# A change to a kernel

A Trainium2 kernel in raw Bass. Each change is traced through the code before it is run; then its result is given, and at the end why.

## The inputs

From the reference program:

~~~python
D_MODEL = 1024
BATCH = 1
SEQ = 256
DEPTH = 2
HEAD_DIM = 64
ROT_DIM = HEAD_DIM // 4
ROPE_THETA = 500000.0
A_HEADS = D_MODEL // HEAD_DIM
A_KV_HEADS = 4
A_GROUP = A_HEADS // A_KV_HEADS
CMP_BLOCK = 32
CMP_STRIDE = 16
CMP_HID = 256
SLC_BLOCK = 64
N_SEL = 16
NSA_WIN = 512
Q_BLOCK = 128
A_Q = A_HEADS * HEAD_DIM
A_KV = A_KV_HEADS * HEAD_DIM
A_SPLITS = tuple(A_Q + i * A_KV for i in range(7))
A_IN = A_Q + 6 * A_KV + 3 * A_HEADS
B_HEADS = D_MODEL // HEAD_DIM
B_KV_HEADS = 2
B_GROUP = B_HEADS // B_KV_HEADS
SWA_WIN = 128
SWA_BLOCK = 128
B_Q = B_HEADS * HEAD_DIM
B_KV = B_KV_HEADS * HEAD_DIM
D_FF = 2816
N_EXPERTS = 8
TOP_K = 2
D_FF_EXPERT = 3584
MOE_BLOCK = 128
N_A_LAYERS = DEPTH // 2
N_B_LAYERS = DEPTH - N_A_LAYERS
N_DENSE = (DEPTH + 1) // 2
N_MOE = DEPTH // 2
ALPHA = (2 * DEPTH) ** 0.25
BETA = (8 * DEPTH) ** -0.25
LN_EPS = 1e-5
NEG = -1e30
FORCE = 1e9
kernel_name = "yoco_nsa_swa_sink_moe_deepnorm"
_drawn_inputs = setup_inputs
def setup_inputs(seed: int = 0) -> dict:
    key = jax.random.key(seed)
    ks = jax.random.split(key, 20)
    f32 = jnp.float32
    nrm = lambda k, shape, s: jax.random.normal(k, shape, f32) * s
    return {
        "x": nrm(ks[0], (BATCH, SEQ, D_MODEL), 1.0),
        "positions": jnp.arange(SEQ, dtype=jnp.int32)[None, :] + jax.random.randint(ks[1], (BATCH, 1), 0, 4096, dtype=jnp.int32),
        "w_in_a": nrm(ks[2], (N_A_LAYERS, D_MODEL, A_IN), D_MODEL ** -0.5),
        "w_out_a": nrm(ks[3], (N_A_LAYERS, A_Q, D_MODEL), BETA * A_Q ** -0.5),
        "cmp_pos": nrm(ks[4], (N_A_LAYERS, 2, CMP_BLOCK, HEAD_DIM), 0.1),
        "cmp_w1": nrm(ks[5], (N_A_LAYERS, 2, CMP_BLOCK * HEAD_DIM, CMP_HID), (CMP_BLOCK * HEAD_DIM) ** -0.5),
        "cmp_w2": nrm(ks[6], (N_A_LAYERS, 2, CMP_HID, HEAD_DIM), CMP_HID ** -0.5),
        "w_kv_shared": nrm(ks[7], (D_MODEL, 2 * B_KV), D_MODEL ** -0.5),
        "w_q_b": nrm(ks[8], (N_B_LAYERS, D_MODEL, B_Q), D_MODEL ** -0.5),
        "w_out_b": nrm(ks[9], (N_B_LAYERS, B_Q, D_MODEL), BETA * B_Q ** -0.5),
        "sinks_b": nrm(ks[10], (N_B_LAYERS, B_HEADS), 0.5),
        "ln_g": 1.0 + nrm(ks[11], (DEPTH, 2, D_MODEL), 0.02),
        "ln_b": nrm(ks[12], (DEPTH, 2, D_MODEL), 0.02),
        "dense_w_in": nrm(ks[13], (N_DENSE, D_MODEL, 2 * D_FF), D_MODEL ** -0.5),
        "dense_w_out": nrm(ks[14], (N_DENSE, D_FF, D_MODEL), BETA * D_FF ** -0.5),
        "moe_router": nrm(ks[15], (N_MOE, D_MODEL, N_EXPERTS), D_MODEL ** -0.5),
        "moe_w_in": nrm(ks[16], (N_MOE, N_EXPERTS, D_MODEL, 2 * D_FF_EXPERT), D_MODEL ** -0.5),
        "moe_w_out": nrm(ks[17], (N_MOE, N_EXPERTS, D_FF_EXPERT, D_MODEL), BETA * D_FF_EXPERT ** -0.5),
    }
def setup_inputs(seed=0):
    import zlib
    import numpy as np
    out = dict(_drawn_inputs(seed))
    spreads = {}
    factors = {'cmp_pos': 3.519, 'sinks_b': 8.0}
    for name, (base, spread) in spreads.items():
        noise = np.random.default_rng([zlib.crc32(name.encode()), seed]).standard_normal(out[name].shape)
        drawn = base * np.exp(spread * noise) if base else spread * noise
        out[name] = __import__('jax').numpy.asarray(drawn.astype(out[name].dtype))
    for name, factor in factors.items():
        out[name] = (out[name] * factor).astype(out[name].dtype)
    return out
~~~

## The kernel

This version passes the check below. Parts that the changes do not touch are left out, as marked.

~~~python
from contextlib import ExitStack
import concourse.bass as bass
from concourse import mybir
from concourse.bass import ds
F32 = mybir.dt.float32
F32R = mybir.dt.float32r
BF16 = mybir.dt.bfloat16
I32 = mybir.dt.int32
ALU = mybir.AluOpType
ACT = mybir.ActivationFunctionType
X = mybir.AxisListType.X
P = 128
SEQ, D, HD = 256, 1024, 64
NT = SEQ // P
DC = D // P
# ... lines 16 to 21 left out
FF, FFE, NE = 2816, 3584, 8
# ... lines 23 to 28 left out
UNIT = 2048
RING = 7
SPLITS = 3
LAG, LAG_V = 4, 6
TWO_PI_PARTS = (6.28125, 1.9350051879882812e-03, 3.0199159819e-07)
def weight_items():
    items = [("in_a", c, k) for c in (2, 3, 4) for k in range(2)] + [("in_a", 5, 0)]
    items += [("in_a", 0, k) for k in range(2)]
    items += [("cmp", c, k) for c in range(2) for k in range(2)]
    items += [("in_a", 1, k) for k in range(2)]
# ... lines 39 to 41 left out
    items += [("q_b", 0, k) for k in range(2)] + [("kv", 0, 0)] + [("q_b", 1, k) for k in range(2)]
    items += [("out_b", c, k) for k in range(2) for c in range(2)]
    return items
ITEMS = weight_items()
N_FIRST = len(ITEMS)
# ... lines 47 to 58 left out
_ORDER = [(N_FIRST + n) % RING for n in range(RING)] + list(range(RING, SLOTS))
# ... lines 60 to 101 left out
PROJ_B = [(k, n, tt, w) for n, (k, w) in enumerate([("qb0", 512), ("kv", 256), ("qb1", 512)]) for tt in range(NT)]
# ... lines 103 to 112 left out
TURNS = {"cmpkv": 2, "slckv": 1, "winkv": 1, "gate": 1, "q0": 2, "q1": 2, "kv": 1, "qb0": 1, "qb1": 1}
def decoder_kernel(nc, x, positions, w_in_a, w_out_a, cmp_pos, cmp_w1, cmp_w2, w_kv_shared, w_q_b, w_out_b,
                   sinks_b, ln_g, ln_b, dense_w_in, dense_w_out, moe_router, moe_w_in, moe_w_out, out):
    ctx = ExitStack()
    with ctx:
        def sb(name, shape, dt=F32):
            return ctx.enter_context(nc.sbuf_tensor(name, shape, dt))
        def sem(name):
            return ctx.enter_context(nc.semaphore(name))
        ident = sb("ident", [P, P])
# ... lines 123 to 133 left out
        pos_i = sb("pos_i", [P, NT], I32)
# ... lines 135 to 140 left out
        posr = sb("posr", [16, 2, P])
        posT = sb("posT", [P, 2, 16])
        w2 = sb("w2", [P, 2, 2, 2, HD])
        router = sb("router", [P, DC, NE])
# ... lines 145 to 147 left out
        sink = sb("sink", [P, 16])
# ... lines 149 to 187 left out
        ring = place(("ring", [P, RING, UNIT], F32))
        wh = place(("wh", [P, SPLITS, UNIT], F32R))
        wl = place(("wl", [P, SPLITS, UNIT], F32R))
# ... lines 191 to 193 left out
        hTh, slot9 = place(("hTh", [P, DC, SEQ], F32R), ("slot9", [P, UNIT], F32))
        hTl, slot10 = place(("hTl", [P, DC, SEQ], F32R), ("slot10", [P, UNIT], F32))
# ... lines 196 to 236 left out
        putT = room(7680, NT, P, of=arena_r)
        zeros = room(12288, 512)
        xg = h[:, 0, :]
        ysb = h[:, 1, :]
        slot_at = [ring[:, s, :] for s in range(RING)] + [room(8192, UNIT), room(10240, UNIT), slot9[:, :], slot10[:, :]]
        bank = [ctx.enter_context(nc.psum_tensor(f"bank{i}", [P, 512], F32)) for i in range(8)]
# ... lines 243 to 250 stand in the diff
        ident_ready = sem("ident_ready")
        consts = sem("consts")
        consts_step = sem("consts_step")
        dve_step = sem("dve_step")
        trig_in = sem("trig_in")
        trig = sem("trig")
# ... lines 257 to 261 left out
        post = sem("post")
# ... lines 263 to 334 left out
        in_a = w_in_a[0].rearrange("(c p) n -> p c n", p=P)
# ... lines 336 to 343 left out
        def start_item(sp, n):
            kind, c, k = ITEMS[n]
            sig = landed[n % RING]
            slot = ring[:, n % RING, :]
            if kind == "in_a":
                w = min(512, A_IN - 512 * c)
                depth = 4 if w == 512 else DC
                sp.dma_start(slot[:, 0:depth * w].rearrange("p (c n) -> p c n", c=depth),
                             in_a[:, 4 * k:4 * k + depth, 512 * c:512 * c + w]).then_inc(sig, 32)
            elif kind == "cmp":
                sp.dma_start(slot.rearrange("p (j n) -> p j n", j=8),
                             cmp_w1[0, c].rearrange("(j p) n -> p j n", p=P)[:, 8 * k:8 * k + 8, :]).then_inc(sig, 32)
            elif kind in ("out_a", "out_b"):
                for b in range(2):
                    dst = slot[b * HD:(b + 1) * HD, :].rearrange("p (r n) -> p r n", r=4)
                    cols = slice(512 * c, 512 * c + 512)
                    src = out_a[b, :, k, :, cols] if kind == "out_a" else out_b[b, :, 4 * k:4 * k + 4, cols]
                    sp.dma_start(dst, src).then_inc(sig, 16)
            elif kind == "dense_in":
                at = k * FF + 256 * c
                sp.dma_start(slot.rearrange("p (c n) -> p c n", c=DC), d_in[:, :, at:at + 256]).then_inc(sig, 32)
            elif kind == "dense_out":
                sp.dma_start(slot.rearrange("p (c n) -> p c n", c=2), d_out[:, 2 * k:2 * k + 2, :]).then_inc(sig, 32)
            elif kind == "kv":
                sp.dma_start(slot.rearrange("p (c n) -> p c n", c=DC), kv_w).then_inc(sig, 32)
            else:
                for b in range(2):
                    sp.dma_start(slot.rearrange("p (c b n) -> p c b n", c=4, b=2)[:, :, b, :],
                                 q_b[:, 4 * k:4 * k + 4, b, c, :]).then_inc(sig, 16)
        def size_of(n):
            return DC * 48 if n < N_FIRST and ITEMS[n][:2] == ("in_a", 5) else UNIT
        BEFORE = [32 * sum(1 for n in range(N_FIRST) if n % RING == s) for s in range(RING)] + [0] * 4
# ... lines 376 to 383 left out
        def slot_of(n):
            return slot_at[n % RING if n < N_FIRST else SLOT[n - N_FIRST]]
        def expert_landed(eng, i, k):
            s = SLOT[k % PER_EXPERT]
            nth = sum(1 for j in range(k + 1) if SLOT[j % PER_EXPERT] == s)
            eng.wait_ge(landed[s], BEFORE[s] + 16 * nth + 16 * SLOT.count(s) * i)
        def expert_used(eng, i, k):
            eng.wait_ge(used, N_FIRST + k + 1 + PER_EXPERT * i)
        def moved(eng, n):
            if n >= 0:
                mine = [m for m in range(n + 1) if MOVER[m] == MOVER[n]]
                eng.wait_ge(moved_v if MOVER[n] == "v" else moved_a, len(mine))
        T_X = 0
        T_A = T_X + 4
# ... lines 398 to 415 left out
        T_JB = first_b[-1] + TURNS["kv"]
# ... lines 417 to 430 left out
        MOVER[late_a[1]:late_a[1] + 2] = "av"
        MOVER[late_b[0]], MOVER[late_b[1]] = "av"
        for first, banks, movers in ((T_X, (4, 5, 6, 7), "vvvv"), (T_H1, (4, 5, 6, 7), "aavv"),
                                     (T_H2, (0, 1, 4, 6), "aavv"), (T_H3, (4, 5, 6, 7), "aavv")):
            MOVER[first:first + 4] = movers
            TBANK[first:first + 4] = banks
# ... lines 437 to 444 stand in the diff
            def expert_item(i, k, expert, first=False):
                kind, f, half = EXPERT[k]
                s = SLOT[k]
                before = last_in_slot(k)
                if not first or before >= 0:
                    sp.wait_ge(split, N_FIRST + before + 1 + PER_EXPERT * i)
                elif s < RING:
                    sp.wait_ge(split, max(n for n in range(N_FIRST) if n % RING == s) + 1)
                elif s < RING + 2:
                    sp.wait_ge(heads_out, 8)
                else:
                    sp.wait_ge(routed, 1)
# ... lines 457 to 463 left out
                sp.dma_start(dst, src.rearrange("e p c n -> (e p) c n")).then_inc(landed[s], 16)
            for k in range(PER_EXPERT):
                if k == ROWS_AT:
                    sp.wait_ge(scattered, 16 * 4)
                    sp.wait_ge(e_added, 1)
                    sp.wait_ge(e_rows, 2)
                    sp.dma_start(xg, xb_by_turn[1]).then_inc(xg_landed, 16)
                expert_item(0, k, 0, first=True)
            sp.sem_inc(y_stored, 1)
            sp.wait_ge(plan_ready, 1)
            last = sp.value_load(turns_i[0:1, 0:1], min_val=NE - 1, max_val=2 * NE - 1)
            def store_rows(i):
                sp.wait_ge(e_y, 2 * i)
                sp.dma_start(xb_by_turn[ds(i - 1, 1)].rearrange("e p n -> (e p) n"), ysb).then_inc(y_stored, 16)
            with sp.Fori(1, last) as i:
                for k in range(PER_EXPERT):
                    if k == ROWS_AT:
                        store_rows(i)
                        sp.wait_ge(e_rows, 2 * i + 2)
                        sp.dma_start(xg, xb_by_turn[ds(i + 1, 1)].rearrange("e p n -> (e p) n")).then_inc(xg_landed, 16)
# ... lines 484 to 488 left out
            for n in range(4):
                sp.wait_ge(h_ready, 12 + n + 1)
                tt, cols = n // 2, slice(512 * (n % 2), 512 * (n % 2) + 512)
                sp.dma_start(out[0, tt * P:tt * P + P, cols], h[:, tt, cols]).then_inc(done, 16)
            sp.wait_ge(done, 16 * 4)
        @block.gpsimd
        def _(pool):
# ... lines 496 to 500 left out
            step(pool.memset(ident[:, :], 0.0))
            step(pool.affine_select(out=ident[:, :], in_=ident[:, :], compare_op=ALU.not_equal, fill=1.0, base=0,
                                    pattern=[[-1, P]], channel_multiplier=1))
            pool.sem_inc(ident_ready, 1)
            step(pool.tensor_copy(identb[:, :], ident[:, :]))
# ... lines 506 to 573 left out
            pool.wait_ge(e_rows, 2 * last + 2)
            pool.sem_inc(rows_stored, 1)
            for tt in range(NT):
                for k in range(2):
                    if tt:
                        pool.wait_ge(summed_rows, 2 * k + 2)
                    pool.indirect_dma_start(h[:, k, :], None, xb[:, :],
# ... lines 581 to 597 stand in the diff
                         .then_inc(ln_landed, 16)
            n_round = [0]
            def split_weights(upto):
                for n in range(n_round[0], upto):
                    if n < N_FIRST:
                        act_e.wait_ge(landed[n % RING], 32 * (n // RING + 1))
                    else:
                        expert_landed(act_e, 0, n - N_FIRST)
# ... lines 606 to 608 left out
                    act_e.activation(wh[:, n % SPLITS, 0:size], slot_of(n)[:, 0:size], ACT.Copy).then_inc(rounded, 1)
                n_round[0] = max(n_round[0], upto)
            def turn_h(first, tt):
                for q in range(2):
                    n = 2 * tt + q
                    act_e.wait_ge(turned, first + n + 1)
# ... lines 615 to 627 stand in the diff
            def stage_part(j, proj, base, nturn, last):
                kind, _, tt, w = proj[j]
                if j == len(proj) - NT:
                    act_e.wait_ge(late_done, 1 if proj is PROJ_A else 2)
                else:
                    act_e.wait_ge(used, last[j // NT] + 1)
# ... lines 634 to 637 left out
                if kind == "cmpkv":
                    act_e.activation(s.rearrange("p (g a d) -> p g a d", g=8, a=2)[:, :, 0, :],
                                     src[:, :].rearrange("p (g d) -> p g d", g=8), ACT.Copy).then_inc(staged_a, 1)
                elif kind in ("slckv", "winkv", "kv"):
                    nk = w // 2
                    v = vz[:, tt, int(kind == "winkv"), 0:nk // P, :].rearrange("p a (c d) -> p a c d", c=3)[:, :, 0::2, :]
                    act_e.activation(v, src[:, nk:w].rearrange("p (a b d) -> p a b d", b=2, d=HD), ACT.Copy)
                    act_e.activation(s[:, 0:nk].rearrange("p (g d) -> p g d", d=HD)[:, :, ROT:],
                                     src[:, 0:nk].rearrange("p (g d) -> p g d", d=HD)[:, :, ROT:], ACT.Copy)\
# ... lines 647 to 649 left out
                elif kind in ("q0", "q1"):
                    act_e.activation(s[:, 0:512].rearrange("p (r b d) -> p b r d", r=4, b=2),
                                     src[:, :].rearrange("p (b r d) -> p b r d", b=2, r=4), ACT.Copy)\
                         .then_inc(staged_a, 1)
                else:
                    act_e.activation(s[:, 0:512].rearrange("p (r b d) -> p b r d", r=4, b=2)[:, :, :, ROT:],
                                     src[:, :].rearrange("p (b r d) -> p b r d", b=2, r=4)[:, :, :, ROT:], ACT.Copy)\
# ... lines 657 to 661 left out
            def copy_projection(eng, n, p, t):
# ... lines 663 to 666 left out
                if kind == "cmpkv":
                    act_e.activation(kcvT[0:64, t, :, cols], src[0:64, :].rearrange("p (g n) -> p g n", g=4), ACT.Copy)
                    lo = 1 if tt == 0 else 0
                    act_e.activation(kcvT[64:128, t, :, tt * P + lo - 1:tt * P + P - 1],
                                     src[64:128, :].rearrange("p (g n) -> p g n", g=4)[:, :, lo:], ACT.Copy)\
                         .then_inc(moved_a, 1)
                elif kind in ("slckv", "winkv"):
                    act_e.activation(kT[:, :, int(kind == "winkv"), cols],
                                     src[:, 0:256].rearrange("p (g n) -> p g n", g=2), ACT.Copy).then_inc(moved_a, 1)
                elif kind in ("q0", "q1"):
                    pb = int(kind[-1])
                    act_e.activation((qrT if t else qT)[:, 4 * pb:4 * pb + 4, cols],
                                     src[:, :].rearrange("p (g n) -> p g n", g=4), ACT.Copy, scale=SCALE)\
                         .then_inc(moved_a, 1)
                elif kind == "kv":
                    act_e.activation(kT[:, 0, 0, cols], src[:, 0:P], ACT.Copy).then_inc(moved_a, 1)
                else:
                    pb = int(kind[-1])
                    act_e.activation(qrT[:, 4 * pb:4 * pb + 4, cols],
                                     src[:, :].rearrange("p (g n) -> p g n", g=4), ACT.Copy, scale=SCALE)\
                         .then_inc(moved_a, 1)
            def projections(proj, base, first, last, upto):
                for m in range(upto):
# ... lines 690 to 695 left out
                    if m == 1 and proj is PROJ_A:
                        act_e.wait_ge(cmp_sum, 1)
                        act_e.activation(cmp_h[:, :, :, :], cmp_in, ACT.Copy).then_inc(cmp_high, 1)
# ... lines 699 to 708 left out
            def along_a(i):
                if i == 3:
                    act_e.wait_ge(cmp_kv, 1)
                    for b in range(2):
                        half = slice(64 * b, 64 * b + 64)
                        ins = act_e.activation(kcbd[half, :, b, :],
                                               bank[TBANK[T_HID]][half, 0:P].rearrange("p (a b n) -> p a b n", a=2, b=2)
                                               [:, :, b, :], ACT.Copy)
# ... lines 717 to 728 left out
            def attention(jobs, base, mbase, of_jobs, n_out, acc_base, swa, along):
                accs = acc_base
                at = ROUND_B if swa else ROUND_A
                for i in range(len(jobs) + LAG_V + 1):
# ... lines 733 to 749 left out
                    if LAG <= i < len(jobs) + LAG and MOVER[of_jobs[i - LAG]] == "a":
# ... lines 751 to 755 left out
                        act_e.activation(pT[:, m % (LAG_V - LAG + 1), :], bank[TBANK[n]][:, :], ACT.Copy).then_inc(moved_a, 1)
# ... lines 757 to 759 left out
                    if i > LAG_V:
                        _, pb, _, tt, _, _, _, _, closes = jobs[i - LAG_V - 1]
                        if closes:
                            act_e.wait_ge(summed, mbase + mains(jobs, i - LAG_V))
                            act_e.activation(hTh[:, 4 * pb:4 * pb + 4, tt * P:tt * P + P],
                                             bank[6 + tt][:, :].rearrange("p (r n) -> p r n", r=4),
                                             ACT.Copy).then_inc(heads_high, 1)
                            accs += 1
            def preload(b, tt, half):
                act_e.activation(bank[b][:, :], h[:, tt, 512 * half:512 * half + 512], ACT.Copy, scale=ALPHA)\
                     .then_inc(preloaded, 1)
            def move_low(first, k):
                for q in range(2):
                    act_e.wait_ge(lowered, 2 * k + q + 1)
                    act_e.activation(hTl[:, 4 * q:4 * q + 4, 0:P],
                                     bank[TBANK[first + q]][:, :].rearrange("p (c n) -> p c n", c=4), ACT.Copy)\
                         .then_inc(moved_a, 1)
            def norm_part(k, first):
# ... lines 778 to 781 left out
                if k < 3:
                    turn_h(first, 0)
                root(1)
                if k < 3:
# ... lines 786 to 788 left out
                    turn_h(first, 1)
# ... lines 790 to 793 left out
            for c in range(N_DENSE + 1):
                if c < N_DENSE:
# ... lines 796 to 801 left out
                    if c == 2:
                        moved(act_e, T_H1 + 3)
# ... lines 804 to 806 left out
                    if c == 3:
                        act_e.wait_ge(zeros_ready, 1)
                        for half in range(2):
                            act_e.dma_start(xb_by_turn[:, :, 512 * half:512 * half + 512].rearrange("s p n -> p s n"),
                                            zeros.rearrange("p (s n) -> p s n", s=1).to_broadcast([P, 2 * NE + 1, 512]))\
                                 .then_inc(zero_filled, 16)
                if c >= 1:
                    act_e.wait_ge(act_ready, c)
                    act_e.activation(actTh[:, 2 * c - 2:2 * c, :],
                                     silu[:, (c - 1) % 2, :].rearrange("p (a n) -> p a n", a=2), ACT.Copy)\
# ... lines 817 to 823 left out
            split_weights(N_FIRST + 1)
            def split_expert(i, k):
                expert_landed(act_e, i, k)
                expert_used(act_e, i, k - SPLITS)
                n = N_FIRST + k
                act_e.activation(wh[:, n % SPLITS, :], slot_at[SLOT[k % PER_EXPERT]], ACT.Copy).then_inc(rounded, 1)
            norm_part(2, T_H3)
            split_weights(N_FIRST + SPLITS)
            act_e.wait_ge(gap_ready, 1)
            act_e.activation(top[:, 5, :, :], top[:, 4, :, :], ACT.Exp).then_inc(gap_exp, 1)
            def take_rows(value):
                for q in range(2):
                    act_e.wait_ge(e_rows, 2 * value + q - 1)
                    act_e.activation(xgTh[:, 4 * q:4 * q + 4, :],
                                     bank[2 + q][:, :].rearrange("p (c n) -> p c n", c=4), ACT.Copy)\
                         .then_inc(e_rows_high, 1)
            def expert_step(i, last=False):
                for k in range(SPLITS, PER_EXPERT + SPLITS):
                    for what, f in EXPERT_WORK.get(k, ()):
# ... lines 843 to 846 left out
                        elif what == "turn":
                            act_e.wait_ge(e_turned, i * FT + f + 2)
                            act_e.activation(eactTh[:, f % 2, :, :],
                                             bank[4 + f % 2][:, :].rearrange("p (c n) -> p c n", c=4), ACT.Copy)\
                                 .then_inc(e_high, 1)
                        elif what == "y":
                            expert_used(act_e, i, PER_EXPERT - 1)
                            if last:
                                for half in range(2):
                                    act_e.activation(yh[:, 512 * half:512 * half + 512], bank[6 + half][:, :], ACT.Copy)\
                                         .then_inc(e_y_high, 1)
                            else:
                                act_e.wait_ge(y_stored, 16 * i + 1)
                                act_e.activation(ysb[:, 0:512], bank[6][:, :], ACT.Copy).then_inc(e_y, 1)
# ... lines 861 to 872 left out
        def _(pe):
            def ready(n):
                pe.wait_ge(split, n + 1)
            def part(n, tile, size=UNIT):
# ... lines 877 to 882 left out
            def both(n, depth, size=UNIT):
                return [part(n, tile, size).rearrange("p (c n) -> p c n", c=depth) for tile in (wh, wl)]
            def turn(n, sources):
                before = [m for m in range(n) if TBANK[m] == TBANK[n]]
                if before:
                    moved(pe, before[-1])
                b = bank[TBANK[n]]
                at = 0
                for src in sources:
                    rows = src.shape[0]
                    ins = pe.transpose(b[:, at:at + rows], src, ident[0:rows, 0:rows])
                    at += rows
                ins.then_inc(turned, 1)
# ... lines 896 to 922 stand in the diff
                                  cc_ == 0, cc_ == DC - 1)
                if tt == NT - 1:
                    ins.then_inc(used, 1)
                elif NT * m >= len(proj) - NT and n > first_item:
                    ins.then_inc(late_done, 1)
            def project_gates(n):
                ready(n)
# ... lines 930 to 932 left out
                                  c == 0, c == DC - 1)
                ins.then_inc(used, 1)
            def project(m, proj, first_item, last):
                if proj[NT * m][0] == "gate":
                    project_gates(first_item[m])
                    return
# ... lines 939 to 944 stand in the diff
                if base + NT * m >= 4:
                    pe.wait_ge(staged_v, base + NT * m - 2)
            def bank_free(b, before):
                moved(pe, [n for n in range(before) if TBANK[n] == b][-1])
            def turn_projection(j, proj, base, first):
                kind = proj[j][0]
# ... lines 951 to 953 left out
                if kind == "cmpkv":
                    for kv in range(2):
                        turn(first[j] + kv, [s[:, (4 * kv + g) * P:(4 * kv + g + 1) * P] for g in range(4)])
# ... lines 957 to 962 left out
                elif kind == "kv":
# ... lines 964 to 978 left out
            for kv in range(2):
                for k in range(2):
                    n = AT["cmp"] + 2 * kv + k
                    ready(n)
                    wts = both(n, 8)
                    for j in range(8):
                        ins = product(bank[0][0:64, 256 * kv:256 * kv + 256],
                                      [t[:, kv, 8 * k + j, :] for t in (cmp_h, cmp_l)], [t[:, j, :] for t in wts],
                                      (k == 0 and j == 0), (k == 1 and j == 7))
                    ins.then_inc(used, 1)
                if kv == 0:
# ... lines 990 to 993 left out
            def along_a(i):
# ... lines 995 to 997 left out
                if i == 1:
                    pe.wait_ge(cmp_act, 1)
                    turn(T_HID, [hid[0:64, kv, c * P:c * P + P] for kv in range(2) for c in range(2)])
                if i == 2:
                    there = bank[TBANK[T_HID]]
                    moved(pe, T_HID)
                    for c in range(2):
                        pe.matmul(there[:, 0:P], w2[:, 0, c, :, :].rearrange("p a d -> p (a d)"),
                                  hidK[:, c, :, :].rearrange("p g n -> p (g n)"), start=(c == 0), stop=(c == 1))
                    for pb in range(2):
                        for c in range(2):
                            ins = pe.matmul(there[:, P + HD * pb:P + HD * pb + HD],
                                            hidV[:, c, pb, :, :].rearrange("p a n -> p (a n)"), w2[:, 1, c, 0, :],
# ... lines 1011 to 1021 left out
            def attention(jobs, base, mbase, of_jobs, acc_base, n_out, along, late, late_at, mix_at, first):
                for i in range(len(jobs) + LAG_V):
# ... lines 1024 to 1028 left out
                    if i < len(jobs):
# ... lines 1030 to 1035 left out
                        if kind == "cmp":
                            pe.wait_ge(kc_ready, 1)
                            moved(pe, late_a[tt])
                            moved(pe, late_a[tt] + 1)
                            mask = cmpmask[:, tt, :].rearrange("p (a n) -> p a n", a=1).to_broadcast([P, 16, 32])
# ... lines 1041 to 1046 left out
                        else:
                            nbr = 512 // (nh * w)
                            if nbr == 1 and pb and opens:
                                moved(pe, late_b[tt])
# ... lines 1051 to 1055 left out
                            mask = mask.rearrange("p (a n) -> p a n", a=1).to_broadcast([P, nh * nbr, wm])
# ... lines 1057 to 1076 left out
                    if i >= LAG_V and jobs[i - LAG_V][0] == "main":
# ... lines 1078 to 1081 left out
                        moved(pe, of_jobs[j])
# ... lines 1083 to 1096 left out
                        if closes and nbr == 2:
                            moved(pe, of_jobs[[x[0] for x in jobs].index("cmp") + tt])
# ... lines 1099 to 1103 left out
            def mix_part(n0, k, half, tt):
# ... lines 1105 to 1107 left out
                if tt == 0:
                    ready(n)
# ... lines 1110 to 1123 left out
            def next_h(k, first, tt):
                for n in range(2 * tt, 2 * tt + 2):
# ... lines 1126 to 1128 left out
                    if before:
                        moved(pe, before[-1])
                    for c in range(4):
                        ins = pe.matmul(bank[TBANK[first + n]][:, c * P:c * P + P],
                                        h[:, tt, (4 * q + c) * P:(4 * q + c + 1) * P], ident[:, :], is_transpose=True,
# ... lines 1134 to 1142 left out
            moved(pe, T_HID - 1)
            moved(pe, T_HID - 2)
# ... lines 1145 to 1147 left out
            keep_warm(7, 1)
            lower_h(0, T_H1)
            keep_warm(7, 7)
            next_h(0, T_H1, 1)
            keep_warm(3, 2)
            for c in range(N_DENSE):
                if c >= 2:
                    pe.wait_ge(act_ready, c - 1)
                for gu in range(2):
                    n = AT["dense_in"] + 2 * c + gu
                    ready(n)
                    wts = both(n, DC)
                    for j in range(2):
                        if c == 0 and gu == 0 and j == 0:
# ... lines 1162 to 1167 left out
                            for k in range(DC):
                                if k % 4 == 0:
                                    moved(pe, T_H1 + k // 4)
                                    moved(pe, T_H1 + 2 + k // 4)
# ... lines 1172 to 1180 left out
            for c, tt in [(c, tt) for c in range(N_DENSE - 2) for tt in range(NT)] +\
                    [(c, tt) for tt in range(NT) for c in range(N_DENSE - 2, N_DENSE)]:
                n = AT["dense_out"] + c
                if tt == 0:
                    ready(n)
# ... lines 1186 to 1198 left out
            keep_warm(3, 1)
            lower_h(1, T_H2)
            out_banks_free(0, len(PROJ_A))
            moved(pe, T_H2)
            project_part(0, PROJ_B, FIRST_B[0], FIRST_B[0], 0)
            next_h(1, T_H2, 1)
            keep_warm(3, 2)
            moved(pe, T_H2 + 2)
            project_part(0, PROJ_B, FIRST_B[0], FIRST_B[0], 1)
            moved(pe, T_H2 + 1)
            project_part(0, PROJ_B, LAST_B[0], FIRST_B[0], 0)
            moved(pe, T_H2 + 3)
# ... lines 1211 to 1221 left out
            moved(pe, T_JB - 1)
            moved(pe, T_JB - 2)
# ... lines 1224 to 1226 left out
            keep_warm(7, 1)
            lower_h(2, T_H3)
            keep_warm(7, 7)
            next_h(2, T_H3, 1)
            keep_warm(2, 5)
            moved(pe, T_H3)
            moved(pe, T_H3 + 2)
            pe.wait_ge(router_low, 1)
            for c in range(DC):
                if c == 4:
                    moved(pe, T_H3 + 1)
                    moved(pe, T_H3 + 3)
# ... lines 1239 to 1241 left out
            keep_warm(2, 6)
            pe.wait_ge(logits_moved, 1)
            for tt in range(NT):
                ins = pe.transpose(bank[6][:, 256 + NE * tt:256 + NE * tt + NE], lgT[:, tt * P:tt * P + P],
                                   ident[0:NE, 0:NE])
            ins.then_inc(routed, 1)
            keep_warm(2, 11)
# ... lines 1249 to 1263 left out
            def turn_rows(i):
                pe.wait_ge(xg_landed, 16 * i + 16)
                for c in range(DC):
                    ins = pe.transpose(bank[2 + c // 4][:, (c % 4) * P:(c % 4) * P + P], xg[:, c * P:c * P + P], ident[:, :])
# ... lines 1268 to 1277 left out
            def expert_step(i, last=False):
                for k, (kind, f, half) in enumerate(EXPERT):
                    n = N_FIRST + k
# ... lines 1281 to 1286 left out
                    pe.wait_ge(split, n + 1 + PER_EXPERT * i)
# ... lines 1288 to 1302 left out
                    if k in TURN_AFTER:
# ... lines 1304 to 1307 left out
                        for j in range(4):
                            ins = pe.transpose(bank[4 + t % 2][:, j * P:j * P + P], act[:, t % 2, j * P:j * P + P],
                                               ident[:, :])
                        ins.then_inc(e_turned, 1)
                        if t == FT - 1 and last:
                            pe.wait_ge(e_put, 1)
                            for tt in range(NT):
                                ins = pe.transpose(bank[5][:, tt * P:tt * P + P], put[:, tt, :], ident[:, :])
# ... lines 1316 to 1319 left out
            keep_warm(2, 4)
# ... lines 1321 to 1326 left out
            keep_warm(2, 5)
# ... lines 1328 to 1330 left out
        def _(dve):
# ... lines 1332 to 1335 left out
                dve.wait_ge(dve_step, n_step[0])
            n_split = [0]
            def split_weights(upto):
                for n in range(n_split[0], upto):
                    dve.wait_ge(rounded, n + 1)
                    size = size_of(n)
                    dve.tensor_tensor(wl[:, n % SPLITS, 0:size], slot_of(n)[:, 0:size],
# ... lines 1343 to 1350 stand in the diff
                        continue
                    dve.wait_ge(high, n_high[0])
# ... lines 1353 to 1359 stand in the diff
            step(dve.tensor_copy(pos_f[:, :], pos_i[:, :]))
            for tt in range(NT):
                step(dve.tensor_scalar(ang[:, 0, tt, :], freq[:, :], pos_f[:, tt:tt + 1], None, ALU.mult))
            a, turns, r = ang[:, 0, :, :], ang[:, 1, :, :], ang[:, 2, :, :]
            step(dve.tensor_scalar(turns, a, 0.15915494309189535, 12582912.0, ALU.mult, ALU.add))
            step(dve.tensor_scalar(turns, turns, 12582912.0, None, ALU.subtract))
            for part in TWO_PI_PARTS:
                step(dve.scalar_tensor_tensor(out=a, in0=turns, scalar=-part, in1=a, op0=ALU.mult, op1=ALU.add))
            step(dve.tensor_scalar(turns, a, 3.1415925, -3.1415925, ALU.min, ALU.max))
            step(dve.tensor_scalar(r, turns, -1.0, None, ALU.mult))
            step(dve.tensor_tensor(r, turns, r, ALU.max))
            dve.tensor_scalar(r, r, -1.0, 1.5707963267948966, ALU.mult, ALU.add).then_inc(trig_in, 1)
            dve.wait_ge(trig, 2)
            dve.tensor_copy(cc[:, :, 8:16], cc[:, :, 0:8])
# ... lines 1374 to 1380 stand in the diff
               .then_inc(router_low, 1)
            def rotate(src, dst, tt, heads):
                wide = [P, heads, ROT]
                c = cc[:, tt, :].rearrange("p (a n) -> p a n", a=1).to_broadcast(wide)
                s = ss[:, tt, :].rearrange("p (a n) -> p a n", a=1).to_broadcast(wide)
                dve.tensor_tensor(rot1[:, 0:heads, :], src, c, ALU.mult)
# ... lines 1387 to 1395 left out
            def stage_part(j, proj, base, nturn):
# ... lines 1397 to 1407 left out
                elif kind in ("slckv", "winkv", "kv"):
# ... lines 1409 to 1422 left out
            def take_turned(j, proj, first):
                kind, _, tt, _ = proj[j]
                cols = slice(tt * P, tt * P + P)
                for t, n in enumerate(turns_of(proj, first, j)):
# ... lines 1427 to 1444 left out
                    elif kind == "kv":
# ... lines 1446 to 1450 left out
            def build_cmp_in():
                moved(dve, first_a[2] - 1)
                moved(dve, first_a[2] - 2)
                for kv in range(2):
                    for g in range(4):
                        by_row = kcvT[:, kv, g, :].rearrange("p (n s two) -> p s n two", s=8, two=2)[:, :, :, 0]
                        for upper in range(2):
                            pos = posT[:, kv, 8 * upper:8 * upper + 8].rearrange("p (j n) -> p j n", n=1)\
                                .to_broadcast([P, 8, N_CMP])
                            ins = dve.tensor_tensor(cmp_in[:, kv, 8 * upper:8 * upper + 8, 16 * g:16 * g + N_CMP],
                                                    by_row[:, :, upper:upper + N_CMP], pos, ALU.add)
                ins.then_inc(cmp_sum, 1)
            def projections(proj, base, first, last, upto):
                for m in range(upto):
# ... lines 1465 to 1470 left out
                    if proj is PROJ_A:
                        if m == 1:
                            build_cmp_in()
                        if m == 2:
                            dve.wait_ge(cmp_high, 1)
                            dve.tensor_tensor(cmp_l[:, :, :, :], cmp_in, cmp_h[:, :, :, :].bitcast(F32), ALU.subtract)\
# ... lines 1477 to 1482 left out
            def along_a(i):
                if i == 1:
# ... lines 1485 to 1488 left out
                    for twice in range(2):
                        ins = dve.tensor_copy(hidV[:, :, :, twice, :].rearrange("p c a (b n) -> p (c a) b n", b=2)
# ... lines 1491 to 1510 left out
            def attention(jobs, base, mbase, of_jobs, n_out, swa, heads, along):
                at = SPLIT_B if swa else SPLIT_A
                for i in range(len(jobs) + LAG_V + 1):
                    if i in at:
                        split_weights(n_out + 1 + at.index(i))
                    if i < len(jobs):
# ... lines 1517 to 1520 left out
                        if kind == "cmp":
# ... lines 1522 to 1524 left out
                            dve.tensor_tensor(ex[i % (LAG + 1)].rearrange("p (k n) -> p k n", n=w), sc,
                                              mxc[:, tt, :].rearrange("p (k n) -> p k n", n=1).to_broadcast([P, 16, w]),
                                              ALU.subtract).then_inc(shifted, 1)
                        elif swa:
# ... lines 1529 to 1531 left out
                            dve.tensor_tensor(sn[:, m, 0:nh], sink[:, h_at:h_at + nh], nb[:, m, 0:nh], ALU.add)\
# ... lines 1533 to 1535 left out
                    if 1 <= i <= len(jobs):
# ... lines 1537 to 1539 left out
                        if kind == "cmp":
# ... lines 1541 to 1546 left out
                            dve.tensor_tensor(e, e, sumc[:, tt, :].rearrange("p (k n) -> p k n", n=1).to_broadcast([P, 16, w]),
                                              ALU.mult).then_inc(normed_v, 1)
                        else:
# ... lines 1550 to 1561 left out
                            else:
                                step(ins)
                                e = ex[(i - 1) % (LAG + 1)].rearrange("p (k n) -> p k n", n=w)
                                dve.tensor_tensor(e, e, rg[:, r8, 0:n4].rearrange("p (k n) -> p k n", n=1)
                                                  .to_broadcast([P, n4, w]), ALU.mult).then_inc(normed_v, 1)
# ... lines 1567 to 1578 left out
                    if i > LAG_V and jobs[i - LAG_V - 1][8]:
# ... lines 1580 to 1583 left out
                        dve.tensor_tensor(hTl[there], bank[6 + tt][:, :].rearrange("p (r n) -> p r n", r=4),
                                          hTh[there].bitcast(F32), ALU.subtract).then_inc(heads_out, 1)
# ... lines 1586 to 1593 left out
            def center(tt, sums):
# ... lines 1595 to 1597 left out
                for at, src in sums:
                    cols = slice(at, at + src.shape[1])
                    chained(dve.scalar_tensor_tensor(out=pre[:, tt, cols], in0=src, scalar=mv[:, tt, 0:1],
                                                     in1=lnp[:, 0, cols], op0=ALU.subtract, op1=ALU.mult))
# ... lines 1602 to 1608 left out
            def norm(k, banks, mixes, after, first, whole):
# ... lines 1610 to 1631 left out
                turn_h(first)
# ... lines 1633 to 1635 left out
            for c in range(N_DENSE + 1):
# ... lines 1637 to 1643 left out
                if c >= 1:
                    dve.wait_ge(act_high, c)
                    there = (slice(None), slice(2 * c - 2, 2 * c), slice(None))
                    dve.tensor_tensor(actTl[there], silu[:, (c - 1) % 2, :].rearrange("p (a n) -> p a n", a=2),
                                      actTh[there].bitcast(F32), ALU.subtract).then_inc(act_low, 1)
# ... lines 1649 to 1653 left out
            split_weights(N_FIRST)
            norm(2, ((0, 1), (2, 3)), 5, AT["out_b"] + 3, T_H3, (1,))
            split_weights(N_FIRST + SPLITS)
# ... lines 1657 to 1677 left out
            dve.tensor_tensor(gap, m2, m1, ALU.subtract).then_inc(gap_ready, 1)
# ... lines 1679 to 1698 left out
            def take_rows(value):
                for q in range(2):
                    dve.wait_ge(e_rows_high, 2 * value + q - 1)
                    there = (slice(None), slice(4 * q, 4 * q + 4), slice(None))
                    dve.tensor_tensor(xgTl[there], bank[2 + q][:, :].rearrange("p (c n) -> p c n", c=4),
                                      xgTh[there].bitcast(F32), ALU.subtract).then_inc(e_rows_low, 1)
# ... lines 1705 to 1719 left out
            def expert_step(i, last=False):
                for k in range(SPLITS, PER_EXPERT + SPLITS):
                    for what, f in EXPERT_WORK.get(k, ()):
# ... lines 1723 to 1728 left out
                        elif what == "turn":
                            dve.wait_ge(e_high, i * FT + f + 1)
                            dve.tensor_tensor(eactTl[:, f % 2, :, :], bank[4 + f % 2][:, :].rearrange("p (c n) -> p c n", c=4),
                                              eactTh[:, f % 2, :, :].bitcast(F32), ALU.subtract).then_inc(e_low, 1)
# ... lines 1733 to 1763 left out
                    if k < PER_EXPERT or not last:
                        n = N_FIRST + k
                        dve.wait_ge(rounded, n + 1 + PER_EXPERT * i)
                        dve.tensor_tensor(wl[:, n % SPLITS, :], slot_at[SLOT[k % PER_EXPERT]],
                                          wh[:, n % SPLITS, :].bitcast(F32), ALU.subtract).then_inc(split, 1)
# ... lines 1769 to 1807 left out
~~~

## The check

Each version is built for the chip and then run in the instruction-level simulator with its race detector on. The run must end, and the outputs must be finite and agree with the reference within bounds. A version can fail by a data race, a semaphore race, a deadlock, NaN or inf, wrong values, a read of memory that it has not written, or a refusal by the build. The simulator fills memory that was never written with NaN and refuses most reads of bytes that still belong to an earlier tile.

## Change 1, to the kernel above

~~~diff
--- before.py
+++ after.py
@@ -243,8 +243,12 @@
         landed = [sem(f"landed{i}") for i in range(SLOTS)]
         rounded = sem("rounded")
         split = sem("split")
+        first_landed = sem("first_landed")
+        posr_landed = sem("posr_landed")
+        half_rounded = sem("half_rounded")
+        half_split = sem("half_split")
         used = sem("used")
-        x_landed = sem("x_landed")
+        x_landed = [sem(f"x_landed{tt}") for tt in range(NT)]
         pos_landed = sem("pos_landed")
         small_landed = sem("small_landed")
         ln_landed = sem("ln_landed")
@@ -437,8 +441,25 @@
         block = ctx.enter_context(nc.Block())
         @block.sync
         def _(sp):
-            sp.wait_ge(x_landed, 16)
-            for n in range(N_FIRST):
+            for tt in range(NT):
+                sp.dma_start(h[:, tt, :], x[0, tt * P:tt * P + P, :]).then_inc(x_landed[tt], 16)
+            sp.dma_start(ring[:, 0, 0:1024].rearrange("p (c n) -> p c n", c=2),
+                         in_a[:, 0:2, 1024:1536]).then_inc(first_landed, 16)
+            sp.dma_start(ring[:, 0, 1024:UNIT].rearrange("p (c n) -> p c n", c=2),
+                         in_a[:, 2:4, 1024:1536]).then_inc(landed[0], 32)
+            start_item(sp, 1)
+            sp.dma_start(pos_i[:, :], positions[0].rearrange("(t p) -> p t", p=P),
+                         allow_slow_non_contiguous=True).then_inc(pos_landed, 16)
+            sp.dma_start(posr[:, :, :], cmp_pos[0].rearrange("v (j a) d -> j v (a d)", a=2)).then_inc(posr_landed, 16)
+            start_item(sp, 2)
+            for kv in range(2):
+                for twice in range(2):
+                    sp.dma_start(w2[:, kv, :, twice, :], cmp_w2[0, kv].rearrange("(c p) d -> p c d", p=P))\
+                      .then_inc(small_landed, 16)
+            sp.dma_start(router[:, :, :], moe_router[0].rearrange("(c p) e -> p c e", p=P),
+                         allow_slow_non_contiguous=True).then_inc(small_landed, 16)
+            sp.dma_start(sink[:, :], sinks_b[0:1, :].to_broadcast([P, 16])).then_inc(small_landed, 16)
+            for n in range(3, N_FIRST):
                 if n >= RING:
                     sp.wait_ge(split, n - RING + 1)
                 start_item(sp, n)
@@ -581,17 +602,6 @@
                                             bass.IndirectOffsetOnAxis(ap=there_i[:, k, tt, :], axis=0)).then_inc(found, 16)
         @block.scalar
         def _(act_e):
-            act_e.dma_start(h[:, :, :], x[0].rearrange("(t p) d -> p t d", p=P)).then_inc(x_landed, 16)
-            act_e.dma_start(pos_i[:, :], positions[0].rearrange("(t p) -> p t", p=P),
-                            allow_slow_non_contiguous=True).then_inc(pos_landed, 16)
-            act_e.dma_start(posr[:, :, :], cmp_pos[0].rearrange("v (j a) d -> j v (a d)", a=2)).then_inc(small_landed, 16)
-            for kv in range(2):
-                for twice in range(2):
-                    act_e.dma_start(w2[:, kv, :, twice, :], cmp_w2[0, kv].rearrange("(c p) d -> p c d", p=P))\
-                         .then_inc(small_landed, 16)
-            act_e.dma_start(router[:, :, :], moe_router[0].rearrange("(c p) e -> p c e", p=P),
-                            allow_slow_non_contiguous=True).then_inc(small_landed, 16)
-            act_e.dma_start(sink[:, :], sinks_b[0:1, :].to_broadcast([P, 16])).then_inc(small_landed, 16)
             def load_norm(k):
                 for part, src in enumerate((ln_g, ln_b)):
                     act_e.dma_start(lnp[:, part, :], src[k // 2, k % 2:k % 2 + 1, :].to_broadcast([P, D]))\
@@ -615,13 +625,18 @@
                     act_e.activation(hTh[:, 4 * q:4 * q + 4, tt * P:tt * P + P],
                                      bank[TBANK[first + n]][:, :].rearrange("p (c n) -> p c n", c=4), ACT.Copy)\
                          .then_inc(high, 1)
-            for tt in range(NT):
-                turn_h(T_X, tt)
+            turn_h(T_X, 0)
+            act_e.wait_ge(first_landed, 16)
+            act_e.activation(wh[:, 0, 0:1024], ring[:, 0, 0:1024], ACT.Copy).then_inc(half_rounded, 1)
+            turn_h(T_X, 1)
+            act_e.wait_ge(landed[0], 32)
+            act_e.activation(wh[:, 0, 1024:UNIT], ring[:, 0, 1024:UNIT], ACT.Copy).then_inc(rounded, 1)
+            n_round[0] = 1
             split_weights(SPLITS)
             act_e.wait_ge(trig_in, 1)
             act_e.activation(ss[:, :, 0:8], ang[:, 1, :, :], ACT.Sin).then_inc(trig, 1)
             act_e.activation(cc[:, :, 0:8], ang[:, 2, :, :], ACT.Sin).then_inc(trig, 1)
-            act_e.wait_ge(small_landed, 16 * 7)
+            act_e.wait_ge(small_landed, 16 * 6)
             act_e.activation(routerh[:, :, :], router[:, :, :], ACT.Copy).then_inc(router_high, 1)
             act_e.wait_ge(ident_ready, 1)
             act_e.activation(nident[:, :], ident[:, :], ACT.Copy, scale=-1.0).then_inc(nident_ready, 1)
@@ -896,27 +911,30 @@
             def turn_h(first):
                 for n in range(4):
                     tt, q = n // 2, n % 2
+                    pe.wait_ge(x_landed[tt], 16)
                     turn(first + n, [h[:, tt, (4 * q + c) * P:(4 * q + c + 1) * P] for c in range(4)])
             def keep_warm(b, n):
                 for _ in range(n):
                     pe.matmul(bank[b][:, :].rearrange("p (k n) -> p k n", n=P), identb[:, :],
                               identb[:, :].rearrange("p (k n) -> p k n", k=1).to_broadcast([P, 4, P]), start=True, stop=True)
             pe.wait_ge(ident_ready, 1)
-            pe.wait_ge(x_landed, 16)
             turn_h(T_X)
-            pe.wait_ge(small_landed, 16 * 7)
-            for kv in range(2):
-                ins = pe.transpose(bank[1][:, 16 * kv:16 * kv + 16], posr[:, kv, :], ident[0:16, 0:16])
-            ins.then_inc(post, 1)
             pe.wait_ge(ident_ready, 2)
-            keep_warm(2, 20)
-            moved(pe, T_X + 3)
+            keep_warm(2, 4)
             def project_part(m, proj, n, first_item, tt):
                 w = proj[NT * m][3]
                 depth = 4 if w == 512 else DC
-                ready(n)
+                if n == 0:
+                    pe.wait_ge(half_split, 1)
+                    moved(pe, T_X + 2 * tt)
+                else:
+                    ready(n)
+                if n == 1:
+                    moved(pe, T_X + 3)
                 wts = both(n, depth, DC * w if w < 256 else UNIT)
                 for c in range(depth):
+                    if n == 0 and c == 2:
+                        ready(0)
                     cc_ = (n - first_item) * depth + c
                     lhs = [t[:, cc_, tt * P:tt * P + P] for t in (hTh, hTl)]
                     ins = product(bank[out_bank(proj, NT * m + tt)][:, 0:w], lhs, [t[:, c, :] for t in wts],
@@ -939,6 +957,11 @@
                 for n in range(first_item[m], last[m] + 1):
                     for tt in range(NT):
                         project_part(m, proj, n, first_item[m], tt)
+                    if n == 0:
+                        pe.wait_ge(posr_landed, 16)
+                        for kv in range(2):
+                            ins = pe.transpose(bank[1][:, 16 * kv:16 * kv + 16], posr[:, kv, :], ident[0:16, 0:16])
+                        ins.then_inc(post, 1)
             def out_banks_free(m, base):
                 if base + NT * m == NT:
                     pe.wait_ge(post_moved, 1)
@@ -1343,8 +1366,8 @@
                                       wh[:, n % SPLITS, 0:size].bitcast(F32), ALU.subtract).then_inc(split, 1)
                 n_split[0] = max(n_split[0], upto)
             n_high = [0]
-            def turn_h(first):
-                for n in range(4):
+            def turn_h(first, quarters=range(4)):
+                for n in quarters:
                     tt, q = n // 2, n % 2
                     n_high[0] += 1
                     if MOVER[first + n] == "a":
@@ -1353,7 +1376,15 @@
                     there = (slice(None), slice(4 * q, 4 * q + 4), slice(tt * P, tt * P + P))
                     dve.tensor_tensor(hTl[there], bank[TBANK[first + n]][:, :].rearrange("p (c n) -> p c n", c=4),
                                       hTh[there].bitcast(F32), ALU.subtract).then_inc(moved_v, 1)
-            turn_h(T_X)
+            turn_h(T_X, (0, 1))
+            dve.wait_ge(half_rounded, 1)
+            dve.tensor_tensor(wl[:, 0, 0:1024], ring[:, 0, 0:1024], wh[:, 0, 0:1024].bitcast(F32), ALU.subtract)\
+               .then_inc(half_split, 1)
+            turn_h(T_X, (2, 3))
+            dve.wait_ge(rounded, 1)
+            dve.tensor_tensor(wl[:, 0, 1024:UNIT], ring[:, 0, 1024:UNIT], wh[:, 0, 1024:UNIT].bitcast(F32), ALU.subtract)\
+               .then_inc(split, 1)
+            n_split[0] = 1
             split_weights(SPLITS)
             dve.wait_ge(pos_landed, 16)
             dve.wait_ge(consts, 2)
@@ -1374,7 +1405,7 @@
             step(dve.tensor_scalar(ss[:, :, 8:16], ss[:, :, 0:8], -1.0, None, ALU.mult))
             dve.wait_ge(post, 1)
             dve.tensor_copy(posT[:, :, :], bank[1][:, 0:32].rearrange("p (v j) -> p v j", v=2)).then_inc(post_moved, 1)
-            dve.wait_ge(small_landed, 16 * 7)
+            dve.wait_ge(small_landed, 16 * 6)
             step(dve.tensor_scalar(nsink[:, :], sink[:, :], -1.0, None, ALU.mult))
             dve.wait_ge(router_high, 1)
             dve.tensor_tensor(routerl[:, :, :], router[:, :, :], routerh[:, :, :].bitcast(F32), ALU.subtract)\
~~~

### Trace

1. The hunks in order.
 - H1: adds `first_landed`, `posr_landed`, `half_rounded`, `half_split`; `x_landed` becomes a list of two.
 - H2: SP issues x in two halves, item 0 in two halves (`first_landed` 16, `landed[0]` 32), items 1 and 2, positions, posr and the small loads. Its loop then runs from 3.
 - H3: the scalar queue loses those loads.
 - H4: ACT turns tt 0, rounds half of slot 0, turns tt 1, rounds the other half. The small wait is 16*6.
 - H5: PE waits `x_landed[tt]`; the posr transposes leave their place; warm-up is 4. `project_part` gets finer waits for n 0 and 1.
 - H6: the posr transposes go into `project` after item 0.
 - H7–H8: DVE `turn_h` takes quarters; slot 0 is split in halves.
 - H9: the DVE small wait is 16*6.

2. Does item 0 arrive complete and in the same layout? `ITEMS[0]` is ("in_a", 2, 0), so w = 512, depth 4, columns 1024:1536, chunks 0:4. The new transfers put chunks 0:2 in elements 0:1024 and chunks 2:4 in 1024:2048 of slot 0. Each side is [128, 2, 512]. The bytes match `start_item`.

3. Is any item lost or issued twice? Item 0 by hand, 1 and 2 by call, then `range(3, N_FIRST)`. Items 3 to 6 need no wait; item 7 waits `split` ≥ 1. Slot 0 still gains 32 for item 0, so item 7 takes `landed[0]` to 64, and `BEFORE`, which counts 32 per item, stays true.

4. Can a wait on `landed[0]` be met by the wrong increments? `act_e.wait_ge(landed[0], 32)` sees only the second half's 32, since the first half posts to `first_landed`. The Trainium skill's DMA page says that two DMAs in flight sharing one semaphore may fill each other's count; the halves have a semaphore each. Item 7 raises `landed[0]` only after `split` 1, which follows `rounded` 1, which follows ACT's wait. No ambiguity.

5. Can item 7 overwrite slot 0 under a reader? ACT's two reads precede `rounded` 1. DVE's first-half subtraction comes before its second on the same queue, and the second carries `split`. The PSUM page states that the VectorE queue is strict FIFO. The first-half reader, moreover, has other instructions after it, among them the turns of quarters 2 and 3 and a wait on `rounded`. Both readers are finished when `split` reaches 1.

6. Counts on `rounded` and `split`. ACT sets `n_round[0] = 1` after its second half incremented `rounded` to 1; `split_weights(3)` then does n = 1, 2, giving 2 and 3. DVE sets `n_split[0] = 1`; its next waits are `rounded` ≥ 2 and 3, leaving `split` 3. A middle item, n = 5, still takes `rounded` ≥ 6. The half semaphores rise once each, to 1.

7. Does PE read a half not yet split? For n = 0, `wts` has depth 4 and chunk c covers 512c to 512c+512. c = 0, 1 lie in 0:1024, covered by `pe.wait_ge(half_split, 1)`; that DVE write follows `half_rounded`, so ACT's `wh` half is covered too. At c = 2 comes `ready(0)`, that is `split` ≥ 1. For tt = 1 both already hold.

8. Are hTh and hTl ready? `MOVER` for T_X is "vvvv", T_X = 0. tt 0, n 0: `moved(pe, 0)` gives `moved_v` ≥ 1, quarter 0, chunks 0..3 of tt 0; `cc_` is 0..3. tt 1, n 0: `moved(pe, 2)` gives ≥ 3, chunks 0..3 of tt 1. n = 1: `moved(pe, 3)` gives ≥ 4, `cc_` 4..7. DVE's `n_high` continues 1, 2, then 3, 4 across its two calls. DVE reads hTh after `high`, so ACT's part is ordered through it. Later items, n ≥ 2, run after the n = 1 wait on the same queue.

9. Deadlock among PE, ACT and DVE? PE issues all four turns first, needing only x and ident. ACT: turned 2, `first_landed`, half 0, turned 4, `landed[0]`, half 1. DVE: high 2, `half_rounded`, `half_split`, high 4, `rounded`, `split` 1. PE's n = 0 then proceeds; tt 1's `moved_v` 3 needs high 3, which needs turned 3, already issued. No edge returns from these to PE's projection.

10. The later `post`. DVE waits `post` only after `split_weights(3)`, positions and trig. PE reaches the posr transposes after item 0, needing `split` 1 and `posr_landed`, both earlier; SP issues posr before item 2. ACT's trig activations need only `trig_in`. PE then waits `post_moved` at m = 1, while item 1 needs `split` 2, already given by DVE. The chain runs forward.

11. Do the posr transposes damage the open accumulation of m = 0? They write bank 1 while items 0 and 1 are halves of one group, and the PSUM page says a starting matmul clears bits over its whole bank. `out_bank` is left out. The waits tell much, however: `out_banks_free` waits `post_moved` only when `base + NT * m == NT`, so bank 1 belongs to one of jobs 2 and 3; had m = 0 used it, the passing kernel would overwrite posr before DVE's read. `staged_v, base + NT * m - 2` shows four banks in turn. PROJ_B starts on the same phase (twelve PROJ_A jobs) beside T_H2's banks (0, 1, 4, 6), with warm-up on 3; this fits 2 and 3 for m = 0.

12. With the single early wait for `moved` 4 gone, does m = 0 write a bank still being drained? T_X occupies banks 4 to 7, and those evacuations may still run. By step 11 m = 0 sits in 2 and 3, so no collision arises. `keep_warm(2, 4)` writes bank 2 on PE itself, before the group's start.

13. The removed waits. small_landed now counts four w2, one router, one sink: 6 × 16 = 96, equal to both visible waits. PE lost its own wait; its w2 reads in `along_a` at i = 2 come after `moved(pe, T_HID)` and after hidK and hidV, which DVE writes far past its own 96 wait. They are ordered through DVE. posr has its own semaphore, and PE is its only visible reader. ACT's `preload` of h is ordered by `turned` after both x waits.

14. Legality. The moved transfers are plain copies on SP, a hardware descriptor queue, with unchanged patterns. ACT and DVE half operands are [128, 1024] in SBUF, with equal starts. `x_landed` as a list is indexed at every printed use; unprinted lines are not guessed at.

15. Weighing: no fault followed from the printed lines. The riskiest new access is PE's read of the first half of `wh` and `wl` slot 0 before `split`, closed by `pe.wait_ge(half_split, 1)` with `ready(0)` at c == 2. The posr transposes inside an open group come next, closed by the bank 1 reasoning of step 11. The forecast is a pass.

Verdict before the run: it passes the check (chance of passing: 90 in 100).

### Result

The version passed the check. It also gave the right result on a Trainium2 chip.

## Why change 1 passed

A near version failed with a semaphore race:

~~~text
SemaphoreRace: PE (I-2349) waits for semaphore $116 x_landed >= 16, which can be met by SP (I-66) (incremented it to 16) and also by SP (I-67) (incremented it to 32): on hardware the wait may pass after either.
~~~

From that version to this one (the hunks that bear on the fault; 3 others are left out):

~~~diff
--- before.py
+++ after.py
@@ -244,8 +244,10 @@
         rounded = sem("rounded")
         split = sem("split")
+        first_landed = sem("first_landed")
+        posr_landed = sem("posr_landed")
         half_rounded = sem("half_rounded")
         half_split = sem("half_split")
         used = sem("used")
-        x_landed = sem("x_landed")
+        x_landed = [sem(f"x_landed{tt}") for tt in range(NT)]
         pos_landed = sem("pos_landed")
         small_landed = sem("small_landed")
@@ -441,12 +443,13 @@
         def _(sp):
             for tt in range(NT):
-                sp.dma_start(h[:, tt, :], x[0, tt * P:tt * P + P, :]).then_inc(x_landed, 16)
-            for half in range(2):
-                sp.dma_start(ring[:, 0, 1024 * half:1024 * half + 1024].rearrange("p (c n) -> p c n", c=2),
-                             in_a[:, 2 * half:2 * half + 2, 1024:1536]).then_inc(landed[0], 16)
+                sp.dma_start(h[:, tt, :], x[0, tt * P:tt * P + P, :]).then_inc(x_landed[tt], 16)
+            sp.dma_start(ring[:, 0, 0:1024].rearrange("p (c n) -> p c n", c=2),
+                         in_a[:, 0:2, 1024:1536]).then_inc(first_landed, 16)
+            sp.dma_start(ring[:, 0, 1024:UNIT].rearrange("p (c n) -> p c n", c=2),
+                         in_a[:, 2:4, 1024:1536]).then_inc(landed[0], 32)
             start_item(sp, 1)
             sp.dma_start(pos_i[:, :], positions[0].rearrange("(t p) -> p t", p=P),
                          allow_slow_non_contiguous=True).then_inc(pos_landed, 16)
-            sp.dma_start(posr[:, :, :], cmp_pos[0].rearrange("v (j a) d -> j v (a d)", a=2)).then_inc(small_landed, 16)
+            sp.dma_start(posr[:, :, :], cmp_pos[0].rearrange("v (j a) d -> j v (a d)", a=2)).then_inc(posr_landed, 16)
             start_item(sp, 2)
             for kv in range(2):
@@ -624,5 +627,5 @@
                          .then_inc(high, 1)
             turn_h(T_X, 0)
-            act_e.wait_ge(landed[0], 16)
+            act_e.wait_ge(first_landed, 16)
             act_e.activation(wh[:, 0, 0:1024], ring[:, 0, 0:1024], ACT.Copy).then_inc(half_rounded, 1)
             turn_h(T_X, 1)
@@ -909,5 +912,5 @@
                 for n in range(4):
                     tt, q = n // 2, n % 2
-                    pe.wait_ge(x_landed, 16 * tt + 16)
+                    pe.wait_ge(x_landed[tt], 16)
                     turn(first + n, [h[:, tt, (4 * q + c) * P:(4 * q + c + 1) * P] for c in range(4)])
             def keep_warm(b, n):
~~~

The riskiest place is the load of `x`, now two transfers in flight at once on SP. PE starts on the first half early, so its wait must mean that half and no other. `x_landed = [sem(f"x_landed{tt}") for tt in range(NT)]`, with `.then_inc(x_landed[tt], 16)` and `pe.wait_ge(x_landed[tt], 16)`, gives each half one semaphore with one incrementer.

In the near version both halves posted to one `x_landed` and PE waited `16 * tt + 16`. For tt = 0 that is 16. The message says this wait can be met by I-66 (to 16) or I-67 (to 32); both are on SP, and the printed code increments `x_landed` only in the two `h` transfers. The second could fill the count while the first is unfinished.

The deciding rule, a semaphore of its own for each in-flight transfer that is waited for separately, follows from the skill's DMA page; the race detector enforces it. The six loads on `small_landed` may share one because both waits ask for the full 96. The near version's `act_e.wait_ge(landed[0], 16)`, with two increments of 16 in flight, has the same shape. The run stopped at `x_landed`, so that is not run. `first_landed` removes it, leaving `landed[0]` one increment of 32 for item 0. The tighter chain also holds: `half_split` covers chunks 0 and 1, `ready(0)` the rest.

The trace in hindsight. Step 4 decided it by naming the shared-semaphore rule, but applied it to `landed[0]` alone; for `x_landed` there is only step 14's "indexed at every printed use", so the place the near version broke is closed in passing. Step 10 is false in "need only `trig_in`": on ACT's queue those activations also follow `split_weights(SPLITS)`, which waits `landed[1]` and `landed[2]` at 32. The chain still runs forward. Steps 11 and 12 infer banks 2 and 3 while `out_bank` is left out, and step 13's hidK writer is partly unprinted. The pass shows no conflict there, without confirming those bank numbers. Step 14's "unchanged patterns" is false for `x`: the one transfer of `h[:, :, :]` became two of `h[:, tt, :]`, the very split that made the semaphore question arise.

To carry over. When one load is split into several DMAs in flight at once so that a consumer can start on the first part, check that each part waited for separately has its own semaphore; a partial count on a shared one does not say which part landed.
